# A change to a kernel

A Trainium2 kernel in raw Bass. Each change is traced through the code before it is run; then its result is given, and at the end why.

## The inputs

From the reference program:

~~~python
D_MODEL = 1024
BATCH = 1
SEQ = 512
DEPTH = 1
DEC_BATCH = 8
DEC_SEQ = 8
PAST_LEN = 4096
PAGE_SIZE = 128
MIX_WIDTH = D_MODEL
SGU_WIDTH = MIX_WIDTH // 2
CONV_WIDTH = MIX_WIDTH - SGU_WIDTH
SGU_HEADS = 4
SGU_HEAD_DIM = SGU_WIDTH // SGU_HEADS
CHUNK = 128
CONV_K = 31
MEM_TOKENS = 256
X_HEADS = 4
X_HEAD_DIM = D_MODEL // X_HEADS
FFN_DIM = 4 * D_MODEL
IN_COLS = 2 * SGU_WIDTH + 2 * CONV_WIDTH
EPS = 1e-6
kernel_name = 'hymba_sgu_conformer_macaron_decoder_step'
_drawn_inputs = setup_inputs
def setup_inputs(seed: int = 0) -> dict:
    key = jax.random.key(seed)
    ks = iter(jax.random.split(key, 48))
    def nrm(shape, scale):
        return jax.random.normal(next(ks), shape, jnp.float32) * scale
    def gain(shape):
        return 1.0 + nrm(shape, 0.02)
    L = DEPTH
    d = D_MODEL
    return {
        'x_prompt': nrm((BATCH, SEQ, d), 1.0),
        'x_sample': nrm((DEC_BATCH, DEC_SEQ, d), 1.0),
        'mem_prompt': nrm((BATCH, MEM_TOKENS, d), 1.0),
        'cache_mem_k': nrm((L, DEC_BATCH, MEM_TOKENS, X_HEADS, X_HEAD_DIM), 1.0),
        'cache_mem_v': nrm((L, DEC_BATCH, MEM_TOKENS, X_HEADS, X_HEAD_DIM), 1.0),
        'state_conv': nrm((L, DEC_BATCH, CONV_K - 1, CONV_WIDTH), 0.5),
        'ffn1_g_pre': gain((L, d)),
        'ffn1_w_gate': nrm((L, d, FFN_DIM), d ** -0.5),
        'ffn1_w_up': nrm((L, d, FFN_DIM), d ** -0.5),
        'ffn1_w_down': nrm((L, FFN_DIM, d), FFN_DIM ** -0.5),
        'ffn1_g_post': gain((L, d)),
        'mix_g_pre': gain((L, d)),
        'mix_w_in': nrm((L, d, IN_COLS), d ** -0.5),
        'sgu_ln_g': gain((L, SGU_WIDTH)),
        'sgu_ln_b': nrm((L, SGU_WIDTH), 0.02),
        'sgu_w_s': nrm((L, SGU_HEADS, CHUNK, CHUNK), CHUNK ** -0.5),
        'sgu_b_s': 1.0 + nrm((L, SGU_HEADS, CHUNK), 0.02),
        'conv_w': nrm((L, CONV_K, CONV_WIDTH), CONV_K ** -0.5),
        'conv_b': nrm((L, CONV_WIDTH), 0.02),
        'conv_ln_g': gain((L, CONV_WIDTH)),
        'conv_ln_b': nrm((L, CONV_WIDTH), 0.02),
        'mix_w_out': nrm((L, MIX_WIDTH, d), MIX_WIDTH ** -0.5),
        'mix_g_post': gain((L, d)),
        'mem_g': gain((L, d)),
        'xattn_g_pre': gain((L, d)),
        'xattn_w_q': nrm((L, d, X_HEADS * X_HEAD_DIM), d ** -0.5),
        'xattn_w_k': nrm((L, d, X_HEADS * X_HEAD_DIM), d ** -0.5),
        'xattn_w_v': nrm((L, d, X_HEADS * X_HEAD_DIM), d ** -0.5),
        'xattn_w_o': nrm((L, X_HEADS * X_HEAD_DIM, d), (X_HEADS * X_HEAD_DIM) ** -0.5),
        'xattn_g_post': gain((L, d)),
        'ffn2_g_pre': gain((L, d)),
        'ffn2_w_gate': nrm((L, d, FFN_DIM), d ** -0.5),
        'ffn2_w_up': nrm((L, d, FFN_DIM), d ** -0.5),
        'ffn2_w_down': nrm((L, FFN_DIM, d), FFN_DIM ** -0.5),
        'ffn2_g_post': gain((L, d)),
    }
def setup_inputs(seed=0):
    import zlib
    import numpy as np
    out = dict(_drawn_inputs(seed))
    spreads = {}
    factors = {'ffn1_g_pre': 3.885,
     'ffn1_g_post': 5.909,
     'sgu_ln_g': 8.091,
     'sgu_ln_b': 8.57,
     'sgu_b_s': 4.702,
     'conv_b': 4.197,
     'conv_ln_g': 7.084,
     'conv_ln_b': 8.0,
     'mix_g_post': 4.064,
     'mem_g': 2.911,
     'xattn_g_pre': 4.992,
     'xattn_g_post': 18.973,
     'ffn2_g_pre': 28.985,
     'ffn2_g_post': 47.087}
    for name, (base, spread) in spreads.items():
        noise = np.random.default_rng([zlib.crc32(name.encode()), seed]).standard_normal(out[name].shape)
        drawn = base * np.exp(spread * noise) if base else spread * noise
        out[name] = __import__('jax').numpy.asarray(drawn.astype(out[name].dtype))
    for name, factor in factors.items():
        out[name] = (out[name] * factor).astype(out[name].dtype)
    return out
~~~

## The kernel

This version passes the check below. Parts that the changes do not touch are left out, as marked.

~~~python
from contextlib import ExitStack
import concourse.bass as bass
from concourse import mybir
F32 = mybir.dt.float32
F32R = mybir.dt.float32r
ACT = mybir.ActivationFunctionType
ALU = mybir.AluOpType
AX_X = mybir.AxisListType.X
ds = bass.ds
PARTS = 2
PDT = F32R
PRODUCTS = [(0, 0), (0, 1), (1, 0)]
P = 128
D = 1024
KT = D // P
FFN = 4096
SEQ = 512
NB = 8
DEC = 8
T = SEQ + NB * DEC
HALF = T // 2
FOLD = T // 4
BLOCKS = FFN // D
MEM = 256
MT = MEM // P
HEADS = 4
SGW = 512
CW = 512
CT = CW // P
TAPS = 31
LEFT = TAPS - 1
GLU_S = LEFT + SEQ
GLU_W = GLU_S + NB * (LEFT + DEC)
EPS = 1e-6
TT = 5
JOBS_PER_BLOCK = 3 * KT
SLABS_PER_BLOCK = JOBS_PER_BLOCK // 2
GROUPS = 8
KH = KT // 2
RAW = 2
P1, P5, P6, P2, P7, P4, P3 = range(7)
def token_tile(i):
    return i * P, (P if i < 4 else NB * DEC)
class Plan:
# ... lines 45 to 47 left out
        self.aux = {}
        self.base = {}
    def job_run(self, name, count):
        self.base[name] = (self.jobs, self.n)
        self.jobs += count
        self.n += count
    def use(self, *names):
        for name in names:
            self.aux[name] = (len(self.aux), self.n)
            self.n += 1
def make_plan():
# ... lines 59 to 67 stand in the diff
    pl.job_run("sv0", 1)
    pl.job_run("sv1", 1)
    pl.use("vt0")
# ... lines 71 to 81 left out
    pl.job_run("v0", 4)
    pl.use("cmean", "sg0", "sg1", "cvar", "sg2", "sg3")
# ... lines 84 to 90 stand in the diff
        for b in (2 * i, 2 * i + 1):
            pl.use(f"kta{b}", f"ktb{b}")
# ... lines 93 to 102 left out
def build(nc, a, out):
    pl = make_plan()
# ... lines 105 to 113 left out
    with ctx:
# ... lines 115 to 141 left out
        osm = sb("osm", [P, CW])
        gsm = sb("gsm", [P, CT, NB * DEC])
# ... lines 144 to 151 left out
        raw = sb("raw", [P, RAW, KT, 256])
        rr = views("region_r", [("R", [P, T], F32), ("acc", [P, T], F32)], [("part", [P, 4, HALF], F32)])
        rw = views("region_w", [("wp", [P, 2, PARTS, KT, P], PDT), ("kT", [P, KT, MEM], F32), ("vtok", [P, MT, D], F32)],
# ... lines 155 to 161 stand in the diff
        ra = views("region_a", [("nb", [P, 7, PARTS, KH, HALF], PDT)], [("n", [P, PARTS, KT, T], PDT)],
# ... lines 163 to 168 stand in the diff
                   [("a3", [P, above], F32), ("kring", [P, 3, MT, D], F32)],
                   [("a4", [P, above], F32), ("ytok", [P, TT, D], F32)])
        rm = views("region_mid", [("mid", [P, PARTS, KT, T], PDT)],
# ... lines 172 to 180 left out
        nb, n, pT, kts, vx, vT, ktok = (ra[k] for k in ("nb", "n", "pT", "kts", "vx", "vT", "ktok"))
        mid, prob, k3, qs = rm["mid"], rm["prob"], rm["k3"], rm["qs"]
# ... lines 183 to 185 left out
        xin, memraw, sv, glu, kring, ytok = (ra[k] for k in ("xin", "memraw", "sv", "glu", "kring", "ytok"))
        sq, sil, psm, os_ = (rt[k] for k in ("sq", "sil", "psm", "os"))
# ... lines 188 to 191 left out
        STAGE = {"ffn1": 0, "ffn2": 1}
# ... lines 193 to 198 left out
        B11, B12, B21, B22 = f[:, k1, t1], f[:, k1, t2], f[:, k2, t1], f[:, k2, t2]
        ROOTS = {"plain": (1.0, 0), "half": (4.0, 1), "query": (float(D // HEADS), 2)}
        GAINS = ["ffn1_g_pre", "ffn1_g_post", "mix_g_pre", "mix_g_post", "mem_g", "xattn_g_pre",
                 "xattn_g_post", "ffn2_g_pre", "ffn2_g_post"]
# ... lines 203 to 208 stand in the diff
        loaded = [sem(f"loaded{i}") for i in range(RAW)]
        whi, wlo = sem("whi"), sem("wlo")
# ... lines 211 to 218 left out
        mem_sq, mem_rt, mem_rs, mem_n = (sem(x) for x in ("mem_sq", "mem_rt", "mem_rs", "mem_n"))
        gate_out, gate_scaled, k_stored, v_stored = (sem(x) for x in ("gate_out", "gate_scaled", "k_stored", "v_stored"))
        normed, turned_b, b_hi, b_lo = sem("normed"), sem("turned_b"), sem("b_hi"), sem("b_lo")
# ... lines 222 to 225 left out
        p1_copied, p6_copied, p7_copied, c22_done = (sem(x) for x in ("p1_copied", "p6_copied", "p7_copied", "c22_done"))
        c21_silu, c11_silu, c22_silu = (sem(x) for x in ("c21_silu", "c11_silu", "c22_silu"))
# ... lines 228 to 234 stand in the diff
                sums[f"{s}{i}"] = made
        sums["cmean"] = {"summed": sem("cmean_summed")}
# ... lines 237 to 247 stand in the diff
        taps_scaled, taps_added = sem("taps_scaled"), sem("taps_added")
        mx_ready, rs_ready, p_ready = sem("mx_ready"), sem("rs_ready"), sem("p_ready")
# ... lines 250 to 252 left out
        vs_used, gs_ready = sem("vs_used"), sem("gs_ready")
        stored, y_stored = sem("stored"), sem("y_stored")
        y_turned, y_out_a, y_out_v = (sem(x) for x in ("y_turned", "y_out_a", "y_out_v"))
        def slot(u):
            return slots[u % 4]
# ... lines 258 to 261 left out
        def aux(name):
            return slot(pl.aux[name][1])
        def flat(s):
            return s[:, :, :].rearrange("p a b -> p (a b)")
        def eight(s):
            return flat(s).rearrange("p (t c) -> p t c", c=P)
# ... lines 268 to 275 left out
        def wait_aux(eng, name):
            eng.wait_ge(filled, pl.aux[name][0] + 1)
        def wait_slot(pe, u, plus=0):
            if u >= 4:
                pe.wait_ge(slot_free[u % 4], u // 4 + plus)
        def wait_use_freed(eng, u):
            eng.wait_ge(slot_free[u % 4], u // 4 + 1)
        def wait_freed(eng, name):
            wait_use_freed(eng, pl.aux[name][1])
        def free(ins, u):
            ins.then_inc(slot_free[u % 4], 1)
        def free_aux(ins, name):
            free(ins, pl.aux[name][1])
# ... lines 289 to 307 left out
        def prepared(J):
            return J - sum(j < J for j in KV) - sum(j < J for j in WINOGRAD)
        def two_before(J):
            J -= 2
            while is_kv(J):
                J -= 2
            return J
# ... lines 315 to 422 left out
        def _(pool):
# ... lines 424 to 466 left out
            pool.dma_start(cv_p[0, 0, :, :], sv[:, 3]).then_inc(stored, 16)
            pool.dma_start(cv_s.rearrange("l b s c -> (l b s) c"), sv[0:NB * DEC, 4]).then_inc(stored, 16)
            for name, dst, rows, done in (("ktok", mem_k_o, ktok, k_stored), ("vtok", mem_v_o, vtok, v_stored)):
                for t in range(MT):
                    wait_freed(pool, f"{name}{t}")
                pool.dma_start(dst.rearrange("l b (t p) h d -> p (l b t) (h d)", p=P), rows[:, :, :]).then_inc(done, 16)
            wait_freed(pool, "glup")
            pool.dma_start(cs_p[0, 0, :, :], osm[64:64 + LEFT, :]).then_inc(stored, 16)
# ... lines 475 to 482 stand in the diff
                else:
                    wait_aux(pool, f"ktb{b - 4}")
                dst = kring[:, b % 4] if b % 4 < 3 else k3[:, :, :]
                pool.dma_start(dst, ck[b].rearrange("(t p) d -> p t d", p=P)).then_inc(ld_k[b % 4], 16)
# ... lines 487 to 500 left out
        def _(act):
            def prepare(J, b=0, products=None):
                if isinstance(b, int):
                    J, b = J + JOBS_PER_BLOCK * b, 0
                if is_kv(J) or J >= pl.jobs:
                    return
                s = J // 2
# ... lines 508 to 516 stand in the diff
                if not is_kv(J):
                    prepare(two_behind(J))
                elif name == "v4" and i >= 2:
                    prepare(J + 2)
                act.wait_ge(job_done, J + 1)
                src = slot(u)[:, 0, 0:cols] if cols else slot(u)[:, :, 0:HALF]
                free(nc.scalar.activation(dst if cols else halves(dst), src, ACT.Copy), u)
            def square(name, t, src):
                if t >= 2:
# ... lines 526 to 536 stand in the diff
                act.wait_ge(spread, NORMS.index(name) + 1)
                nc.scalar.activation(R[:, 0:HALF], spread_of(name, 0), ACT.Copy)
                free_aux(nc.scalar.activation(R[:, HALF:T], spread_of(name, 1), ACT.Copy), name)
# ... lines 540 to 543 left out
            def pre_norm(post, pre, g, job, kind="plain", dst=n):
# ... lines 545 to 562 stand in the diff
            def ffn(name, post, beside=None):
                J0, u0 = pl.base[name]
                def b_high(dst, src):
                    nc.scalar.activation(dst, src, ACT.Copy).then_inc(b_hi, 1)
# ... lines 567 to 578 stand in the diff
                        act.wait_ge(job_done, J0 + 4)
                        high(e, sil[:, e])
                def second_pair():
                    for k, (dst, src) in enumerate(((P5, B11), (P7, B12), (P6, B22))):
                        act.wait_ge(turned_b, 4 * STAGE[name] + k + 1)
                        b_high(nb[:, dst, 0], src)
                    for e in range(2):
                        prepare(J0 + 6 + e)
                        act.wait_ge(job_done, J0 + 4 + e + 1)
# ... lines 588 to 654 left out
                def groups(g0, b):
                    for g in range(g0, GROUPS):
                        last, after_up = g == GROUPS - 1, g % 2 == 0 and g > g0
# ... lines 658 to 704 left out
                with act.Fori(1, BLOCKS - 1) as b:
# ... lines 706 to 720 stand in the diff
                act.dma_start(graw[row:row + rows, :], src).then_inc(ld_small, 16)
# ... lines 722 to 737 left out
            def memory_roots():
                act.wait_ge(ld_mem, 16)
                for t in range(MT):
                    if t:
                        act.wait_ge(mem_sq, t)
                    nc.scalar.activation(memjunk, memraw[:, t], ACT.Square, accum_out=mss[:, t:t + 1]).then_inc(mem_sq, 1)
# ... lines 744 to 755 stand in the diff
                prepare(pl.base["glu0"][0] + 4 + e)
            for r in range(2):
# ... lines 758 to 760 left out
                for ct in range(CT):
                    dst = glu[:, ct, GLU_S + 38 * 4 * r:GLU_S + 38 * 4 * (r + 1)].rearrange("p (b k) -> p b k", b=4)[:, :, 0:LEFT]
# ... lines 763 to 768 stand in the diff
                    if ct == 0:
                        wait_freed(act, "state0")
                        wait_freed(act, "state1")
                    if ct >= 2:
                        act.wait_ge(taps_added, ct - 1)
# ... lines 774 to 842 left out
            for t in range(CT):
                act.wait_ge(act_b, t + 1)
                nc.scalar.activation(mid[:, 0, 4 + t], f[:, 4 + t], ACT.Copy).then_inc(mid_hi, 1)
# ... lines 846 to 849 left out
            def rows_turned(name, rows):
                for t in range(MT):
# ... lines 852 to 879 stand in the diff
                                     f[:, t, SEQ:T].rearrange("p (g b k) -> p g b k", g=2, b=4), ACT.Copy).then_inc(qs_ready, 1)
# ... lines 881 to 938 left out
            nc.scalar.activation(ytok[0:NB * DEC, 4], flat(aux("y4"))[0:NB * DEC, :], ACT.Copy).then_inc(y_out_a, 1)
        @block.vector
        def _(dve):
            V = nc.vector
            def prepare(J, b=0):
                if isinstance(b, int):
                    J, b = J + JOBS_PER_BLOCK * b, 0
                if is_kv(J) or J >= pl.jobs:
# ... lines 947 to 954 stand in the diff
                dve.wait_ge(*normed_to(name, "squared", t + 1))
                if t > 1:
                    dve.wait_ge(*normed_to(name, "added", t - 1))
                V.tensor_tensor(acc[:, :], sq[:, 0] if t == 1 else acc[:, :], sq[:, t % 2], ALU.add)\
                    .then_inc(sums[name]["added"], 1)
# ... lines 960 to 978 stand in the diff
                                               op0=ALU.mult, op1=ALU.mult).then_inc(sums[post]["scaled"], 1)
                    if 1 <= t <= KT:
                        dve.wait_ge(*normed_to(post, "scaled", t))
                        V.tensor_tensor(h[:, t - 1], h[:, t - 1], f[:, t - 1], ALU.add).then_inc(sums[post]["done"], 1)
# ... lines 983 to 990 stand in the diff
            def scale_gate(name, e):
                dve.wait_ge(gate_out, GATE0[name] + e + 1)
                V.tensor_tensor(sil[:, e], sil[:, e], R[:, :], ALU.mult).then_inc(gate_scaled, 1)
            def ffn(name, post, g_pre, beside=None):
                J0, u0 = pl.base[name]
                def b_low(k, dst, src):
                    dve.wait_ge(b_hi, 8 * STAGE[name] + k + 1)
                    V.tensor_tensor(dst[:, 1], src, dst[:, 0].bitcast(F32), ALU.subtract).then_inc(b_lo, 1)
# ... lines 999 to 1001 left out
                def multiply(i, e):
                    dve.wait_ge(job_done, J0 + i + 1)
                    free(V.tensor_tensor(halves(sil[:, e]), slot(u0 + i)[:, :, 0:HALF], halves(sil[:, e]), ALU.mult), u0 + i)
                def first_pair():
# ... lines 1006 to 1008 left out
                    for t in range(KT):
                        V.scalar_tensor_tensor(out=f[:, t], in0=h[:, t], scalar=gain[g_pre][t], in1=R[:, :],
# ... lines 1011 to 1024 stand in the diff
                        prepare(J0 + 4 + e)
# ... lines 1026 to 1028 left out
                def second_pair():
                    base = 4 * STAGE[name]
                    dve.wait_ge(b_lo, 8 * STAGE[name] + 4)
                    V.tensor_tensor(B11, B11, B12, ALU.subtract).then_inc(turned_b, 1)
# ... lines 1033 to 1126 left out
                def groups(g0, b):
                    for g in range(g0, GROUPS):
                        last, after_up = g == GROUPS - 1, g % 2 == 0 and g > g0
# ... lines 1130 to 1193 left out
                    down(b)
                last = BLOCKS - 1
# ... lines 1196 to 1203 stand in the diff
                o, m = token_tile(i)
                wait_aux(dve, f"x{i}")
                free_aux(V.tensor_copy(h[:, :, o:o + m], eight(aux(f"x{i}"))[:, :, 0:m]), f"x{i}")
            for i in range(TT):
# ... lines 1208 to 1215 stand in the diff
                dve.wait_ge(mem_rt, 1)
                V.reciprocal(mss, mss).then_inc(mem_rs, 1)
                dve.wait_ge(mem_rs, 1)
# ... lines 1219 to 1230 stand in the diff
                ct = 2 * g + e
                src = slot(u + 2 + e)
                dve.wait_ge(gate_scaled, GATE0[f"glu{g}"] + e + 1)
                dve.wait_ge(job_done, J + 2 + e + 1)
# ... lines 1235 to 1237 left out
                dst = glu[:, ct, GLU_S:GLU_W].rearrange("p (b k) -> p b k", b=NB)[:, :, LEFT:LEFT + DEC]
# ... lines 1239 to 1244 left out
            def conv(pair, beside):
                for e in range(2):
                    wait_use_freed(dve, pl.base[f"glu{pair}"][1] + 2 + e)
                for k in range(TAPS):
                    for step in beside.get(k, ()):
                        step()
                    done = 2 * (pair * TAPS + k)
                    for e in range(2):
                        ct = 2 * pair + e
                        w = convw[:, ct, k:k + 1]
                        dst, src = f[:, 4 + ct, 0:SEQ], glu[:, ct, k:k + SEQ]
# ... lines 1256 to 1317 left out
            for t in range(CT):
                ins = V.scalar_tensor_tensor(out=halves(f[:, 4 + t]), in0=aux("cmean")[:, :, 0:HALF], scalar=-1.0 / CW,
# ... lines 1320 to 1345 left out
            wait_freed(dve, "cvar")
# ... lines 1347 to 1350 left out
            for t in range(CT):
                dve.wait_ge(mid_hi, HI0["mix"] + 4 + t + 1)
                V.tensor_tensor(mid[:, 1, 4 + t], f[:, 4 + t], mid[:, 0, 4 + t].bitcast(F32), ALU.subtract)\
# ... lines 1354 to 1368 stand in the diff
                free_aux(V.tensor_copy(kts[:, b % 2, :, P:2 * P], eight(aux(f"ktb{b}"))), f"ktb{b}")
            def sample_scores(b):
# ... lines 1371 to 1413 left out
            dve.wait_ge(mid_hi, HI0["att"] + KT + 1)
            for g in range(2):
# ... lines 1416 to 1422 stand in the diff
            for i in (1, 3):
                dve.wait_ge(y_turned, 4 + i + 1)
                V.tensor_copy(ytok[:, i, 512:D], aux(f"y{i}")[:, 1, :]).then_inc(y_out_v, 1)
        @block.tensor
        def _(pe):
# ... lines 1428 to 1434 stand in the diff
            def start_job(name, i, b=0):
                J, u = pl.base[name][0] + i, pl.base[name][1] + i
                wait_slot(pe, u, 6 * b)
                pe.wait_ge(wlo, prepared(J) + 1 + b * KT)
                return J, u
            def job(name, i, X, need=None, b=0):
                J, u = start_job(name, i, b)
                for kt in range(KT):
                    if need:
                        need(kt)
                    job_products(J, u, X, kt)
# ... lines 1446 to 1455 left out
            def half_of(tile):
                return lambda part, kt, half: tile[:, part, kt, half * HALF:(half + 1) * HALF]
# ... lines 1458 to 1460 left out
            def turn(name, tiles):
                wait_slot(pe, pl.aux[name][1])
                for dst, src in tiles:
                    m = src.shape[0]
                    ins = pe.transpose(dst, src, ident[0:m, 0:m])
                ins.then_inc(filled, 1)
# ... lines 1467 to 1477 left out
            def sum_tile(name, t, count, src):
                if t == 0:
                    wait_slot(pe, pl.aux[name][1])
                if name == "cmean":
                    for half in range(2):
                        ins = pe.matmul(aux(name)[:, half, 0:HALF], ones[:, :], src[:, half * HALF:(half + 1) * HALF],
                                        start=t == 0, stop=t == count - 1)
                else:
                    ins = fold_in(name, src, t == 0, t == count - 1)
                if t < count - 1:
# ... lines 1488 to 1519 stand in the diff
                def operand(xi, kt, half):
                    k = kt % KH
# ... lines 1522 to 1566 left out
                def block_of(g0, b):
# ... lines 1568 to 1586 left out
                    first = start_job(name, 16, b)
# ... lines 1588 to 1591 left out
                    second = start_job(name, 17, b)
                    down_part(*second, range(0, 6))
                    down_part(*first, range(6, 8))
                    down_part(*second, range(6, 8))
# ... lines 1596 to 1607 stand in the diff
            for i in range(TT):
# ... lines 1609 to 1616 left out
            turn("convw", [(eight(aux("convw"))[:, ct, 0:TAPS], cwraw[:, ct * P:(ct + 1) * P]) for ct in range(CT)])
            pe.wait_ge(ld_ws, 16)
# ... lines 1619 to 1631 stand in the diff
                o, m = token_tile(i)
                pieces.append((flat(aux("rcol"))[0:m, i * P:(i + 1) * P], R[:, o:o + m]))
            wait_freed(pe, "pre2")
            turn("rcol", pieces)
            wait_freed(pe, "mem0")
            wait_freed(pe, "mem1")
# ... lines 1638 to 1673 left out
            for t in range(CT):
                pe.wait_ge(*normed_to("cvar", "squared", t + 1))
                sum_tile("cvar", t, CT, sq[:, t % 2])
# ... lines 1677 to 1697 stand in the diff
            def sample_scores(b):
# ... lines 1699 to 1763 left out
            for half in range(2):
                for kt in range(KT):
                    if half == 0:
                        wait_freed(pe, f"pv{kt}")
                    elif kt == 0:
# ... lines 1769 to 1775 stand in the diff
                job("o", i, half_of(mid))
            sum_squares("post3")
# ... lines 1778 to 1781 left out
            for kt in range(KT):
                pe.wait_ge(*normed_to("post4", "done", kt + 1))
# ... lines 1784 to 1815 left out
~~~

## The check

Each version is built for the chip and then run in the instruction-level simulator with its race detector on. The run must end, and the outputs must be finite and agree with the reference within bounds. A version can fail by a data race, a semaphore race, a deadlock, NaN or inf, wrong values, a read of memory that it has not written, or a refusal by the build. The simulator fills memory that was never written with NaN and refuses most reads of bytes that still belong to an earlier tile. The race detector takes semaphore waits and drains, with what follows from them, as order. Queue order serves between TensorE's matmuls and transposes, except in the row-tile case below; on another engine it does not order a compute instruction's write after an earlier compute instruction's read, whatever the distance. It also counts as data races, when nothing orders them, two engines on one PSUM bank and 32-partition quadrant, reads included; two matmuls from different row tiles of one tiling mode into one bank and quadrant; and two Pool instructions in which different Q7 cores both read or both write the same 16 partitions, the cores being counted from each operand's start partition. A wait on an engine's compute instruction covers its earlier compute instructions. Most reads of SBUF or PSUM bytes last written under another tensor's name are refused, padding included.

## Change 1, to the kernel above

~~~diff
--- before.py
+++ after.py
@@ -59,9 +59,9 @@
     pl = Plan()
     pl.use("x0", "x1", "gains", "x2", "x3", "x4", "convw", "spatial", "pre1")
     pl.job_run("ffn1", BLOCKS * JOBS_PER_BLOCK)
-    pl.use("post1", "mem0", "mem1", "pre2")
+    pl.use("post1", "pre2")
     pl.job_run("glu0", 4)
-    pl.use("state0", "state1")
+    pl.use("state0", "state1", "mem0", "mem1")
     pl.job_run("glu1", 4)
     pl.use("rcol")
     pl.job_run("k0", 2)
@@ -84,7 +84,7 @@
     pl.job_run("v4", 4)
     pl.use("ktok0", "ktok1")
     pl.job_run("out", 8)
-    pl.use("post2", "vtok0", "vtok1", "glup", "glus", "pre3")
+    pl.use("vtok0", "post2", "vtok1", "glup", "glus", "pre3")
     pl.job_run("q", 8)
     for i in range(4):
         pl.use(f"sc{i}")
@@ -155,7 +155,8 @@
                    [("wu", [P, 7, PARTS, KH, P], PDT), ("q13", [P, 2, KH, P], F32)],
                    [("wp_", [P, 2, PARTS, KT, P], PDT), ("b12", [P, PARTS, KH, HALF], PDT)],
                    [("wpv", [P, 2, PARTS, KT, P], PDT), ("v5", [P, MT, D], F32)],
-                   [("wp__", [P, 2, PARTS, KT, P], PDT), ("kT_", [P, KT, MEM], F32), ("memT", [P, KT, MEM], F32)])
+                   [("wp__", [P, 2, PARTS, KT, P], PDT), ("kT_", [P, KT, MEM], F32), ("memT", [P, KT, MEM], F32)],
+                   [("wpx", [P, 2, PARTS, KT, P], PDT), ("mix_x", [P, PARTS, KT, P], PDT)])
         R, acc, part = (rr[k] for k in ("R", "acc", "part"))
         wp, kT, vtok, wu, q13, b12, memT, v5 = (rw[k] for k in ("wp", "kT", "vtok", "wu", "q13", "b12", "memT", "v5"))
         above = PARTS * KT * T
@@ -163,6 +164,8 @@
                    [("pT", [P, 8, SEQ], F32), ("kts", [P, 2, KT, MEM], F32)],
                    [("pT_", [P, 8, SEQ], F32), ("vx", [P, 2, MT, D], F32)],
                    [("vT", [P, KT, MEM], F32), ("ktok", [P, MT, D], F32)],
+                   [("xb", [P, 5 * PARTS * KH * HALF], PDT), ("ffn_x", [P, PARTS, KT, P], PDT)],
+                   [("xc", [P, above], PDT), ("q_x", [P, PARTS, KT, P], PDT)],
                    [("a0", [P, above], F32), ("xin", [P, TT, D], F32)],
                    [("a1", [P, above], F32), ("sv", [P, TT, SGW], F32), ("glu", [P, CT, GLU_W], F32)],
                    [("a2", [P, above], F32), ("memraw", [P, MT, D], F32)],
@@ -203,6 +206,27 @@
         gain = {name: [gvec[:, 8 * i + t:8 * i + t + 1] for t in range(KT)] for i, name in enumerate(GAINS)}
         CV0 = 8 * len(GAINS)
         convb, clg, clb = ([gvec[:, CV0 + 4 * i + t:CV0 + 4 * i + t + 1] for t in range(CT)] for i in range(3))
+        NORMED = {"ffn1": ra["ffn_x"], "glu0": rw["mix_x"], "q": ra["q_x"], "ffn2": ra["ffn_x"]}
+        def weights(J):
+            for name, place in NORMED.items():
+                i = J - pl.base[name][0]
+                if i in (1, 3):
+                    return place
+                if i == 2:
+                    return wp[:, 1]
+            return wp[:, J % 2]
+        def last_user(J):
+            for name in NORMED:
+                i = J - pl.base[name][0]
+                if i == 1 or name == "ffn1" and i in (0, 2):
+                    return None
+                if i == 2:
+                    return J - 3
+                if i == 4:
+                    return J - 4
+                if i == 5:
+                    return J - 3
+            return two_before(J)
         slot_free = [sem(f"slot_free{i}") for i in range(4)]
         job_done = sem("job_done")
         filled = sem("filled")
@@ -228,7 +252,7 @@
         c21_mul, c11_mul, c22_mul = (sem(x) for x in ("c21_mul", "c11_mul", "c22_mul"))
         gated, mid_hi, mid_ready = sem("gated"), sem("mid_hi"), sem("mid_ready")
         sums = {}
-        for s, parts in (("pre", ("squared", "recip", "added", "summed", "hi", "ready")),
+        for s, parts in (("pre", ("squared", "recip", "summed", "hi", "ready")),
                          ("post", ("squared", "recip", "added", "scaled", "done"))):
             made = {x: sem(f"{s}_{x}") for x in parts}
             for i in range(1, 5):
@@ -237,11 +261,11 @@
         sums["cvar"] = {x: sem(f"cvar_{x}") for x in ("squared", "recip", "summed")}
         NORMS = ("pre1", "post1", "pre2", "cvar", "post2", "pre3", "post3", "pre4", "post4")
         rooted, spread = sem("rooted"), sem("spread")
-        PER_NORM = {"squared": KT, "recip": 1, "summed": 3, "hi": KT, "ready": KT, "scaled": KT, "done": KT}
+        PER_NORM = {"squared": KT, "recip": 1, "summed": KT - 1, "hi": KT, "ready": KT, "scaled": KT, "done": KT}
         def normed_to(s, x, count):
             if s[0] != "p":
                 return sums[s][x], count
-            each = (4 if s.startswith("pre") else KT - 2) if x == "added" else PER_NORM[x]
+            each = KT - 2 if x == "added" else PER_NORM[x]
             return sums[s][x], (int(s[-1]) - 1) * each + count
         sv_st, sv_mv, sv_rt, sv_rs, sv_n, sv_b = (sem(x) for x in ("sv_st", "sv_mv", "sv_rt", "sv_rs", "sv_n", "sv_b"))
         conv_step, cc_ready, cn_ready, act_b = (sem(x) for x in ("conv_step", "cc_ready", "cn_ready", "act_b"))
@@ -475,8 +499,10 @@
             wait_freed(pool, "glus")
             pool.dma_start(cs_s[0, :, LEFT - DEC:LEFT, :], osm[0:NB * DEC, :]).then_inc(stored, 16)
             pool.wait_ge(stored, 16 * 5)
-            for b in range(NB):
-                if b < 3:
+            for b in (1, 2, 0, 3, 4, 5, 6, 7):
+                if b == 0:
+                    pool.wait_ge(job_done, pl.base["q"][0] + 4)
+                elif b < 3:
                     pool.wait_ge(job_done, pl.base["out"][0] + 1)
                 elif b == 3:
                     pool.wait_ge(job_done, pl.base["out"][0] + 8)
@@ -508,9 +534,9 @@
                 act.wait_ge(loaded[s % RAW], 16 * (s // RAW + 1) + b * 16 * SLABS_PER_BLOCK // RAW)
                 if products:
                     act.wait_ge(*products)
-                elif J >= 2:
-                    act.wait_ge(job_done, two_before(J) + 1 + b * JOBS_PER_BLOCK)
-                nc.scalar.activation(wp[:, J % 2, 0], raw[:, s % RAW, :, (J % 2) * P:(J % 2 + 1) * P], ACT.Copy)\
+                elif last_user(J) is not None:
+                    act.wait_ge(job_done, last_user(J) + 1 + b * JOBS_PER_BLOCK)
+                nc.scalar.activation(weights(J)[:, 0], raw[:, s % RAW, :, (J % 2) * P:(J % 2 + 1) * P], ACT.Copy)\
                     .then_inc(whi, 1)
             def copy_job(name, i, dst, cols=None):
                 J, u = pl.base[name][0] + i, pl.base[name][1] + i
@@ -526,11 +552,13 @@
                     act.wait_ge(*normed_to(name, "added", max(t - 2, 1)))
                 nc.scalar.activation(sq[:, t % 2] if src.ndim == 2 else halves(sq[:, t % 2]), src, ACT.Square)\
                     .then_inc(sums[name]["squared"], 1)
-            def root(name, n_features, kind="plain"):
+            def root(name, n_features, kind="plain", beside=None):
                 k, col = ROOTS[kind]
                 wait_aux(act, name)
                 nc.scalar.activation(folded[:, :], aux(name)[:, 0, 0:FOLD], ACT.Sqrt, scale=k / n_features,
                                      bias=epst[:, col:col + 1]).then_inc(rooted, 1)
+                if beside:
+                    beside()
                 if name != "cvar":
                     root_spread(name)
             def root_spread(name):
@@ -545,18 +573,17 @@
                 for t in range(KT):
                     if post:
                         act.wait_ge(*normed_to(post, "done", t + 1))
-                    elif t in (0, 3):
-                        prepare(t // 3)
+                    elif t in (0, 2, 4):
+                        prepare(t // 2)
                     nc.scalar.activation(dst[:, 0, t], h[:, t], ACT.Copy, scale=gain[g][t]).then_inc(sums[pre]["hi"], 1)
                     if t >= 2:
-                        act.wait_ge(*normed_to(pre, "added", t // 2))
+                        act.wait_ge(*normed_to(pre, "summed", t - 1))
                     nc.scalar.activation(sq[:, t % 2], h[:, t], ACT.Square).then_inc(sums[pre]["squared"], 1)
-                prepare(pl.base[job][0] + 2)
-                root(pre, D, kind)
+                root(pre, D, kind, lambda: prepare(pl.base[job][0] + 3))
             def gates(name, i, func, ahead=False):
                 J, u = pl.base[name][0] + i, pl.base[name][1] + i
                 for e in range(2):
-                    if e or not ahead:
+                    if not ahead:
                         prepare(J + e + 2)
                     wait_use_freed(act, u + e)
                     nc.scalar.activation(sil[:, e], sil[:, e], func).then_inc(gate_out, 1)
@@ -567,12 +594,13 @@
                 def high(tile, src):
                     nc.scalar.activation(mid[:, 0, tile], src, ACT.Copy).then_inc(mid_hi, 1)
                 def first_pair():
+                    act.wait_ge(normed, KT * STAGE[name] + KH)
+                    b_high(nb[:, P2, 0], B21)
+                    b_high(nb[:, P3, 0], B22)
                     gates(name, 0, ACT.Silu, True)
                     act.wait_ge(normed, KT * (STAGE[name] + 1))
                     b_high(nb[:, P1, 0], B11)
                     b_high(b12[:, 0], B12)
-                    b_high(nb[:, P2, 0], B21)
-                    b_high(nb[:, P3, 0], B22)
                     for e in range(2):
                         prepare(J0 + e + 4)
                         wait_use_freed(act, u0 + 2 + e)
@@ -706,15 +734,19 @@
                     groups(0, b)
                     down(b)
                 groups(0, BLOCKS - 1)
+                behind = J0 + BLOCKS * JOBS_PER_BLOCK
                 for i in range(KT):
-                    prepare(J0 + 16 + i + 2, BLOCKS - 1)
+                    if i < KT - 1:
+                        prepare(J0 + 16 + i + 2, BLOCKS - 1)
                     wait_use_freed(act, u0 + (BLOCKS - 1) * JOBS_PER_BLOCK + 16 + i)
                     square(post, i, f[:, i])
                     if i == 0:
                         warm(ACT.Sqrt)
+                    if i == KT - 2:
+                        prepare(behind + 1)
                     if beside and i == 4:
                         beside()
-                root(post, D, "half")
+                root(post, D, "half", lambda: prepare(behind + 2))
             act.wait_ge(eps_set, 3)
             warm(ACT.Copy)
             for row, rows, src in VECTORS[:6]:
@@ -744,12 +776,6 @@
                 act.wait_ge(mem_sq, MT)
                 nc.scalar.activation(mss, mss, ACT.Sqrt, scale=1.0 / D, bias=epst[:, 0:1]).then_inc(mem_rt, 1)
             ffn("ffn1", "post1", memory_roots)
-            for t in range(MT):
-                wait_aux(act, f"mem{t}")
-                for kt in range(KT):
-                    ins = nc.scalar.activation(memT[:, kt, t * P:(t + 1) * P], eight(aux(f"mem{t}"))[:, kt, :], ACT.Copy,
-                                               scale=gain["mem_g"][kt])
-                free_aux(ins, f"mem{t}")
             pre_norm("post1", "pre2", "mix_g_pre", "glu0")
             gates("glu0", 0, ACT.Sigmoid, True)
             for e in range(2):
@@ -763,6 +789,12 @@
                     src = aux(f"state{r}")[:, 0, ct * P:ct * P + 120].rearrange("p (b k) -> p b k", b=4)
                     ins = nc.scalar.activation(dst, src, ACT.Copy)
                 free_aux(ins, f"state{r}")
+            for t in range(MT):
+                wait_aux(act, f"mem{t}")
+                for kt in range(KT):
+                    ins = nc.scalar.activation(memT[:, kt, t * P:(t + 1) * P], eight(aux(f"mem{t}"))[:, kt, :], ACT.Copy,
+                                               scale=gain["mem_g"][kt])
+                free_aux(ins, f"mem{t}")
             def scale_windows(ct, first, last):
                 if first == 1:
                     wait_use_freed(act, pl.base[f"glu{ct // 2}"][1] + 2 + ct % 2)
@@ -852,28 +884,39 @@
                     wait_aux(act, f"{name}{t}")
                     free_aux(nc.scalar.activation(rows[:, t], flat(aux(f"{name}{t}")), ACT.Copy), f"{name}{t}")
             rows_turned("ktok", ktok)
-            def project(job, post):
+            def project(job, post, beside=None):
+                behind = pl.base[job][0] + KT
                 for t in range(KT):
                     J, u = pl.base[job][0] + t, pl.base[job][1] + t
-                    prepare(J + 2)
+                    if t < KT - 1:
+                        prepare(J + 2)
                     act.wait_ge(job_done, J + 1)
                     square(post, t, slot(u)[:, :, 0:HALF])
                     if t == 0:
                         warm(ACT.Sqrt)
                     free(nc.scalar.activation(halves(f[:, t]), slot(u)[:, :, 0:HALF], ACT.Copy), u)
-                root(post, D)
-            project("out", "post2")
-            rows_turned("vtok", vtok)
-            wait_aux(act, "glup")
-            free_aux(nc.scalar.activation(osm[64:64 + LEFT, :], aux("glup")[0:LEFT, 0, :], ACT.Copy), "glup")
-            wait_aux(act, "glus")
-            free_aux(nc.scalar.activation(osm[0:NB * DEC, :], aux("glus")[0:NB * DEC, 0, :], ACT.Copy), "glus")
+                    if t == KT - 2:
+                        if job == "out":
+                            act.wait_ge(stored, 16 * 3)
+                        prepare(behind + 1)
+                def before_spread():
+                    prepare(behind + 2)
+                    if beside:
+                        beside()
+                root(post, D, beside=before_spread)
+            def rows_of_mix():
+                rows_turned("vtok", vtok)
+                wait_aux(act, "glup")
+                free_aux(nc.scalar.activation(osm[64:64 + LEFT, :], aux("glup")[0:LEFT, 0, :], ACT.Copy), "glup")
+                wait_aux(act, "glus")
+                free_aux(nc.scalar.activation(osm[0:NB * DEC, :], aux("glus")[0:NB * DEC, 0, :], ACT.Copy), "glus")
+            project("out", "post2", rows_of_mix)
             act.wait_ge(k_stored, 16)
             pre_norm("post2", "pre3", "xattn_g_pre", "q", "query")
             warm(ACT.Exp)
             act.wait_ge(qs_zero, 1)
             for t in range(KT):
-                if t:
+                if t >= 2:
                     prepare(pl.base["q"][0] + t + 2)
                 wait_use_freed(act, pl.base["q"][1] + t)
                 nc.scalar.activation(qs[:, t].rearrange("p g (b c) -> p g b c", b=4)[:, :, :, 0:DEC],
@@ -947,8 +990,8 @@
                     return
                 s = J // 2
                 dve.wait_ge(whi, prepared(J) + 1 + b * KT)
-                V.tensor_tensor(wp[:, J % 2, 1], raw[:, s % RAW, :, (J % 2) * P:(J % 2 + 1) * P],
-                                wp[:, J % 2, 0].bitcast(F32), ALU.subtract).then_inc(wlo, 1)
+                V.tensor_tensor(weights(J)[:, 1], raw[:, s % RAW, :, (J % 2) * P:(J % 2 + 1) * P],
+                                weights(J)[:, 0].bitcast(F32), ALU.subtract).then_inc(wlo, 1)
             def add_square(name, t):
                 if t == 0 or t == KT - 1:
                     return
@@ -960,19 +1003,15 @@
             def reciprocal(name):
                 dve.wait_ge(rooted, NORMS.index(name) + 1)
                 V.reciprocal(folded[:, :], folded[:, :]).then_inc(sums[name]["recip"], 1)
-                if name != "cvar":
-                    wait_freed(dve, name)
             def low_part(pre, g, t, dst=n):
                 dve.wait_ge(*normed_to(pre, "hi", t + 1))
                 V.scalar_tensor_tensor(out=dst[:, 1, t], in0=h[:, t], scalar=gain[g][t], in1=dst[:, 0, t].bitcast(F32),
                                        op0=ALU.mult, op1=ALU.subtract).then_inc(sums[pre]["ready"], 1)
-                if t % 2:
-                    dve.wait_ge(*normed_to(pre, "squared", t + 1))
-                    if t > 1:
-                        dve.wait_ge(*normed_to(pre, "summed", t // 2))
-                    V.tensor_tensor(acc[:, :], sq[:, 0], sq[:, 1], ALU.add).then_inc(sums[pre]["added"], 1)
-            def post_norm(post, g, pre=None, gpre=None, dst=n):
+            def post_norm(post, g, pre=None, gpre=None, dst=n, behind=None):
                 reciprocal(post)
+                if behind:
+                    prepare(pl.base[behind][0] + 2)
+                wait_freed(dve, post)
                 for t in range(KT + 2):
                     if t < KT:
                         V.scalar_tensor_tensor(out=f[:, t], in0=f[:, t], scalar=gain[g][t], in1=R[:, :],
@@ -983,8 +1022,9 @@
                     if pre and t >= 2:
                         low_part(pre, gpre, t - 2, dst)
             def pre_sum(pre, job):
-                prepare(pl.base[job][0] + 2)
                 reciprocal(pre)
+                prepare(pl.base[job][0] + 3)
+                wait_freed(dve, pre)
             def take_scaled(dst, J, u):
                 dve.wait_ge(job_done, J + 1)
                 free(V.tensor_tensor(halves(dst), slot(u)[:, :, 0:HALF], halves(R[:, :]), ALU.mult), u)
@@ -1011,14 +1051,13 @@
                                                op0=ALU.mult, op1=ALU.mult).then_inc(normed, 1)
                     take_scaled(sil[:, 0], J0, u0)
                     take_scaled(sil[:, 1], J0 + 1, u0 + 1)
-                    prepare(J0 + 3)
+                    dve.wait_ge(normed, KT * (STAGE[name] + 1))
+                    b_low(0, nb[:, P2], B21)
+                    b_low(1, nb[:, P3], B22)
                     for e in range(2):
                         scale_gate(name, e)
-                    dve.wait_ge(normed, KT * (STAGE[name] + 1))
-                    b_low(0, nb[:, P1], B11)
-                    b_low(1, b12, B12)
-                    b_low(2, nb[:, P2], B21)
-                    b_low(3, nb[:, P3], B22)
+                    b_low(2, nb[:, P1], B11)
+                    b_low(3, b12, B12)
                     for e in range(2):
                         dve.wait_ge(gate_scaled, GATE0[name] + e + 1)
                         multiply(2 + e, e)
@@ -1196,8 +1235,11 @@
                 groups(0, last)
                 for i in range(KT):
                     take_down(i, last)
-                    prepare(J0 + 16 + i + 2, last)
+                    if i < KT - 1:
+                        prepare(J0 + 16 + i + 2, last)
                     add_square(post, i)
+                    if i == KT - 2:
+                        prepare(J0 + BLOCKS * JOBS_PER_BLOCK + 1)
                     if beside and i == 5:
                         beside()
             for i in (1, 3):
@@ -1208,8 +1250,8 @@
                 wait_freed(dve, f"x{i}")
             wait_freed(dve, "gains")
             for t in range(KT):
-                if t in (0, 3):
-                    prepare(t // 3)
+                if t in (0, 2, 4):
+                    prepare(t // 2)
                 low_part("pre1", "ffn1_g_pre", t, mid)
             pre_sum("pre1", "ffn1")
             def memory_rows():
@@ -1219,12 +1261,12 @@
                 for t in range(MT):
                     V.tensor_scalar(memraw[:, t], memraw[:, t], mss[:, t:t + 1], None, ALU.mult).then_inc(mem_n, 1)
             ffn("ffn1", "post1", "ffn1_g_pre", memory_rows)
-            post_norm("post1", "ffn1_g_post", "pre2", "mix_g_pre")
+            post_norm("post1", "ffn1_g_post", "pre2", "mix_g_pre", behind="glu0")
             pre_sum("pre2", "glu0")
             def glu_gate(g, e):
                 J, u = pl.base[f"glu{g}"]
                 take_scaled(sil[:, e], J + e, u + e)
-                if g or e:
+                if g:
                     prepare(J + e + 2)
             def glu_value(g, e):
                 J, u = pl.base[f"glu{g}"]
@@ -1354,15 +1396,18 @@
                     .then_inc(mid_ready, 1)
             def project(job, post):
                 for t in range(KT):
-                    prepare(pl.base[job][0] + t + 2)
+                    if t < KT - 1:
+                        prepare(pl.base[job][0] + t + 2)
                     add_square(post, t)
+                    if t == KT - 2:
+                        prepare(pl.base[job][0] + KT + 1)
             project("out", "post2")
-            post_norm("post2", "mix_g_post", "pre3", "xattn_g_pre")
+            post_norm("post2", "mix_g_post", "pre3", "xattn_g_pre", behind="q")
             pre_sum("pre3", "q")
             for t in range(KT):
                 J, u = pl.base["q"]
                 take_scaled(f[:, t], J + t, u + t)
-                if t:
+                if t >= 2:
                     prepare(J + t + 2)
             def keys_turned(b):
                 wait_aux(dve, f"ktb{b}")
@@ -1416,7 +1461,7 @@
                 ins = V.tensor_tensor(sample_out(1, g), turned_out(g), sample_out(0, g).bitcast(F32), ALU.subtract)
             free_aux(ins, "pvt")
             project("o", "post3")
-            post_norm("post3", "xattn_g_post", "pre4", "ffn2_g_pre", mid)
+            post_norm("post3", "xattn_g_post", "pre4", "ffn2_g_pre", mid, "ffn2")
             pre_sum("pre4", "ffn2")
             ffn("ffn2", "post4", "ffn2_g_pre")
             post_norm("post4", "ffn2_g_post")
@@ -1428,7 +1473,7 @@
             def job_products(J, u, X, kt):
                 for k, (wi, xi) in enumerate(PRODUCTS):
                     for half in range(2):
-                        ins = pe.matmul(slot(u)[:, half, 0:HALF], wp[:, J % 2, wi, kt], X(xi, kt, half),
+                        ins = pe.matmul(slot(u)[:, half, 0:HALF], weights(J)[:, wi, kt], X(xi, kt, half),
                                         start=kt == 0 and k == 0, stop=kt == KT - 1 and k == len(PRODUCTS) - 1)
                 if kt == KT - 1:
                     ins.then_inc(job_done, 1)
@@ -1488,32 +1533,39 @@
                     ins.then_inc(sums[name]["summed"], 1)
                 else:
                     ins.then_inc(filled, 1)
-            def sum_squares(name):
+            def sum_squares(name, first=None, second=None):
                 wait_slot(pe, pl.aux[name][1])
                 pe.wait_ge(*normed_to(name, "added", KT - 2))
                 fold_in(name, acc, True, False)
+                if first:
+                    first()
                 pe.wait_ge(*normed_to(name, "squared", KT))
                 fold_in(name, sq[:, (KT - 1) % 2], False, True).then_inc(filled, 1)
+                if second:
+                    second()
                 spread_out(name)
             def jobs_normed(name, pre, count, src=n):
                 J, u = pl.base[name]
-                for t in range(KT + 2):
-                    if t in (0, 2):
-                        wait_slot(pe, u + t // 2)
+                def part(i, t):
                     if t == 0:
-                        pe.wait_ge(wlo, prepared(J) + 1)
+                        wait_slot(pe, u + i)
+                        pe.wait_ge(wlo, prepared(J + i) + 1)
+                    job_products(J + i, u + i, half_of(src), t)
+                for t in range(KT + 1):
                     if t < KT:
                         pe.wait_ge(*normed_to(pre, "ready", t + 1))
-                        job_products(J, u, half_of(src), t)
-                    if t >= 2 and t % 2 == 0:
-                        pe.wait_ge(*normed_to(pre, "added", t // 2))
-                        sum_tile(pre, t // 2 - 1, KT // 2, acc)
-                    if t == 2:
-                        pe.wait_ge(wlo, prepared(J + 1) + 1)
-                    if t >= 2:
-                        job_products(J + 1, u + 1, half_of(src), t - 2)
+                        part(0, t)
+                    if t:
+                        pe.wait_ge(*normed_to(pre, "squared", t))
+                        sum_tile(pre, t - 1, KT, sq[:, (t - 1) % 2])
+                        part(1, t - 1)
+                    if t >= 4:
+                        part(2, t - 4)
+                part(2, KT - 3)
                 spread_out(pre)
-                for i in range(2, count):
+                part(2, KT - 2)
+                part(2, KT - 1)
+                for i in range(3, count):
                     job(name, i, half_of(src))
             def ffn(name, pre):
                 J0, u0 = pl.base[name]
@@ -1596,12 +1648,14 @@
                     for i in range(2, KT):
                         job(name, 16 + i, half_of(mid), b=b)
                 jobs_normed(name, pre, 4, mid)
-                pe.wait_ge(b_lo, 8 * STAGE[name] + 4)
+                def operand_ready(kt):
+                    if kt in (0, KH):
+                        pe.wait_ge(b_lo, 8 * STAGE[name] + (4 if kt else 2))
                 for i in range(4, 8):
-                    job(name, i, operand)
+                    job(name, i, operand, operand_ready if i == 4 else None)
                 pe.wait_ge(b_lo, 8 * STAGE[name] + 8)
                 block_of(4, 0)
-                with pe.Fori(1, BLOCKS) as b:
+                for b in range(1, BLOCKS):
                     block_of(0, b)
             pe.wait_ge(id_set, 2)
             pe.wait_ge(const_set, 1)
@@ -1619,13 +1673,13 @@
             turn("spatial", [(eight(aux("spatial"))[:, hd, :], wsr[:, hd, :]) for hd in range(4)])
             ffn("ffn1", "pre1")
             sum_squares("post1")
-            for t in range(MT):
-                pe.wait_ge(mem_n, t + 1)
-                turn(f"mem{t}", [(eight(aux(f"mem{t}"))[:, kt, :], memraw[:, t, kt * P:(kt + 1) * P]) for kt in range(KT)])
             jobs_normed("glu0", "pre2", 4)
             pe.wait_ge(ld_st, 16)
             for r in range(2):
                 turn(f"state{r}", [(eight(aux(f"state{r}"))[:, ct, 0:120], straw[:, r, ct * P:(ct + 1) * P]) for ct in range(CT)])
+            for t in range(MT):
+                pe.wait_ge(mem_n, t + 1)
+                turn(f"mem{t}", [(eight(aux(f"mem{t}"))[:, kt, :], memraw[:, t, kt * P:(kt + 1) * P]) for kt in range(KT)])
             jobs("glu1", half_of(n), None, 4)
             pieces = []
             for i in range(TT):
@@ -1677,21 +1731,24 @@
             spatial((2, 3))
             spread_out("cvar")
             memory_jobs("v4", 4)
-            def turn_rows(name, src):
-                for t in range(MT):
-                    turn(f"{name}{t}", [(eight(aux(f"{name}{t}"))[:, ft, :], src[:, ft, t * P:(t + 1) * P]) for ft in range(KT)])
-            turn_rows("ktok", kT)
+            def turn_row(name, src, t):
+                turn(f"{name}{t}", [(eight(aux(f"{name}{t}"))[:, ft, :], src[:, ft, t * P:(t + 1) * P]) for ft in range(KT)])
+            for t in range(MT):
+                turn_row("ktok", kT, t)
             jobs("out", half_of(mid), lambda kt: pe.wait_ge(mid_ready, MID0["mix"] + kt + 1))
-            sum_squares("post2")
-            for e in range(2):
-                wait_use_freed(pe, pl.base["v4"][1] + e)
-                wait_use_freed(pe, pl.base["v4"][1] + 2 + e)
-            turn_rows("vtok", vT)
-            for e in range(4):
-                wait_use_freed(pe, pl.base["glu1"][1] + e)
-            turn("glup", [(aux("glup")[0:LEFT, 0, ct * P:(ct + 1) * P], glu[:, ct, SEQ:SEQ + LEFT]) for ct in range(CT)])
-            pe.wait_ge(gs_ready, 1)
-            turn("glus", [(aux("glus")[0:NB * DEC, 0, ct * P:(ct + 1) * P], gsm[:, ct, :]) for ct in range(CT)])
+            def first_rows():
+                for e in range(2):
+                    wait_use_freed(pe, pl.base["v4"][1] + e)
+                    wait_use_freed(pe, pl.base["v4"][1] + 2 + e)
+                turn_row("vtok", vT, 0)
+            def other_rows():
+                turn_row("vtok", vT, 1)
+                for e in range(4):
+                    wait_use_freed(pe, pl.base["glu1"][1] + e)
+                turn("glup", [(aux("glup")[0:LEFT, 0, ct * P:(ct + 1) * P], glu[:, ct, SEQ:SEQ + LEFT]) for ct in range(CT)])
+                pe.wait_ge(gs_ready, 1)
+                turn("glus", [(aux("glus")[0:NB * DEC, 0, ct * P:(ct + 1) * P], gsm[:, ct, :]) for ct in range(CT)])
+            sum_squares("post2", first_rows, other_rows)
             jobs_normed("q", "pre3", KT)
             for e in range(4):
                 wait_use_freed(pe, pl.base["q"][1] + 4 + e)
@@ -1769,7 +1826,7 @@
                         turn_samples()
                         wait_freed(pe, "pvt")
                     for k, (wi, xi) in enumerate(PRODUCTS):
-                        ins = pe.matmul(slot(u)[:, half, 0:HALF], wp[:, J % 2, wi, kt], mid[:, xi, kt, half * HALF:(half + 1) * HALF],
+                        ins = pe.matmul(slot(u)[:, half, 0:HALF], weights(J)[:, wi, kt], mid[:, xi, kt, half * HALF:(half + 1) * HALF],
                                         start=kt == 0 and k == 0, stop=kt == KT - 1 and k == len(PRODUCTS) - 1)
             ins.then_inc(job_done, 1)
             for i in range(1, KT):
~~~

### Trace

1. Hunks in order.
   - Plan: `mem0/mem1` move behind `state1`, and `vtok0` moves ahead of `post2`.
   - Views `mix_x`, `ffn_x` and `q_x` are added. `weights(J)` and `last_user(J)` choose buffers and waits.
   - `pre_added` goes, and `summed` counts 7 per pre norm.
   - Pool loads keys in the order 1, 2, 0, 3 to 7.
   - ACT `prepare`, `root`, `pre_norm`, `gates`, `first_pair`, `ffn` tail, memory copies and `project` change.
   - DVE prepares, `low_part`, `post_norm` and `b_low` order change.
   - PE `weights`, `sum_squares`, `jobs_normed`, `operand_ready`, an unrolled block loop and the turn order change.

2. Does the plan match PE order? After ffn1, PE issues post1, glu0 with pre2, state0, state1, mem0, mem1, glu1, as planned. For the mixer, vtok0 is turned inside `sum_squares("post2")` before its last fold raises `filled`. Then come vtok1, glup, glus and pre3. Both `filled` and `u//4` follow the plan.

3. Bytes of the new views.
   - `wp` takes 16384, so `mix_x` is 16384..24576 in region_w. It overlaps wu (0..28672), b12 and kT, but not memT (24576 up).
   - In region_a an nb part is 9216 bytes, so `ffn_x` is 46080..54272, inside P4 (index 5). P7 ends at 46080 and P3 starts at 55296.
   - `q_x` is 36864..45056: sv rows 0 to 3, memraw and kring slot 0. `n` ends at 36864.

4. Who last used `mix_x` when glu0 job 1 is written with `last_user` None? ACT writes it at i = 6, after `wait_use_freed` of down job 6. Every read of wu and b12 precedes down job 6 on PE. The DVE low part waits `whi`. kT is written only by the k jobs, after glu0 job 3. Ordered.

5. `ffn_x` in ffn1 covers part of xin (36864..57344). ACT writes at t = 2, after reading h[:, 0] and h[:, 1] over all T, which needs all five token tiles turned. The wait for them is in left-out lines, but the h read itself rests on it. P4 is not in the first pair; `high` waits `job_done, J0 + 4` before the second pair, so job 3 has read `ffn_x`. In ffn2 the older bytes are kring slots, consumed before o.

6. `q_x` over sv: ACT has `act.wait_ge(stored, 16 * 3)`. Can another increment make up 48? cs_p waits for glup and cs_s for glus, both freed by ACT after this wait. The total is five, so the remaining three are cv_p, cv_s and one in left-out lines. 48 then needs all three complete. Key tile 0 overwrites `q_x` only after `job_done >= q + 4`, when job 3 is done. Tiles 1 and 2 start at 45056, beyond it.

7. `last_user` by hand.
   - i = 2 uses wp[:, 1], last read by base-1, which is J-3.
   - i = 3 reuses the place of job 1, J-2.
   - i = 4 uses wp[:, 0] after job 0, J-4.
   - i = 5 uses wp[:, 1] after job 2, J-3.
   - i = 0 takes base-2.
   
   In the later ffn blocks only i of 16 and above are ordinary jobs, so a symbolic b meets no special case.

8. Prepare order on both engines.
   - ffn1: 0, 1, 2 at t = 0, 2, 4, then 3 in the root, then 4, 5.
   - glu0: +0 and +1 at i = 6, +2 after post1's root, +3 after pre2's, +4 and +5 after the gate.
   - q: +0, +1 at t = 6, +2, +3, then t + 2 from t = 2. ffn2 likewise.
   
   DVE matches each. `rooted` is raised before `beside`, so the DVE reciprocal does not wait on the prepare. Behind ffn2, `J >= pl.jobs` returns.

9. `jobs_normed` trips. At t = 1 PE folds tile 0 before part(1, 0) waits for wlo; ACT prepares job 1 at its t = 2 before waiting for summed 1. At t = 4 part(2, 0) needs job 2, which ACT prepares after needing only summed 2. At t = 8 part(1, 7) finishes job 1 before `spread_out`, so the +3 prepare can pass. Part 2 covers 0..4, then 5, 6, 7. No cycle.

10. PSUM: jobs u, u+1, u+2 and the norm at u-1 take all four slots. u-2 is post1, glus or post3, freed before. For ffn1 it is `spatial`, whose release is in left-out lines. Accumulations sit in separate slots, so no start flag clears another group's bits; the Trainium skill's PSUM page limits that clearing to one bank and its quadrants.

11. sq: ACT overwrites sq[t % 2] after `summed >= t - 1`, which covers tile t-2. With 7 per norm, the last tile raises `filled`, awaited by the root. The tile-6 DVE read of a post norm is covered by the `done` wait. acc is no longer written by pre norms.

12. Post2: ACT does the root, prepares +2, then `rows_of_mix`. glus needs the slot of vtok0, freed there by ACT. PE reaches `spread_out` afterwards and ACT then copies the spread. vT is read before `n` overwrites it, and vtok frees precede `pre_norm`.

13. Memory turns after glu0: memraw (36864..45056) meets neither `n` nor glu (from 47104). mem0's slot is that of glu0 job 2, freed by the DVE value step. sv is written later.

14. `first_pair`: ACT waits `normed` for KH tiles, then reads B21 and B22 with index k2. Are those tiles 0..3? DVE writes f in order t = 0..7. The slices k1 and k2 are in left-out lines. `operand_ready` wants only P2 and P3 at kt = 0 and P1, b12 at KH, which fits k2 being the first half. Were k2 tiles 4 to 7, this would be a data race. The printed lines agree with one another. Indices of b_hi and b_lo match in the new order P2, P3, P1, b12, and P3 meets no live byte.

15. The unrolled block loop passes integers into the same waits: `plus=6*b` and `b*KT`. Nothing printed objects.

16. No fault follows from the printed lines. The riskiest new accesses are the early reads of B21/B22, closed by `normed >= KH` with k2 the first half, and `q_x` over sv, closed by the `stored` wait. The forecast is a pass, with a race as the alternative.

Verdict before the run: it passes the check (chance of passing: 75 in 100).

### Result

The version passed the check. It also gave the right result on a Trainium2 chip.

## Why change 1 passed

A near version failed with a data race:

~~~text
PsumBankConflict: PSUM bank conflict (core 0): Activation READ(slot0) and the earlier PE WRITE(slot0) both use PSUM bank 0, partitions 0-31, and nothing orders them: the earlier instruction is PE instruction #5811 and engine Activation is only synchronized with PE instructions through #5810.
Prior Instruction I-12102 :  PE Matmult wait:S[post_squared]>=16 out=[dt.float32@slot0_set:[[1024, 32], [1, 144]]] in=[dt.float32@sq_set+576:[[1152, 128], [1, 144]], dt.float32@ones_set:[[128, 128], [1, 32]]] start_tensor_calc=False stop_tensor_calc=True tile_size=(128, 32) tile_position=(0, 0) 
[cut]
~~~

From that version to this one:

~~~diff
--- before.py
+++ after.py
@@ -85,5 +85,5 @@
     pl.use("ktok0", "ktok1")
     pl.job_run("out", 8)
-    pl.use("post2", "vtok0", "vtok1", "glup", "glus", "pre3")
+    pl.use("vtok0", "post2", "vtok1", "glup", "glus", "pre3")
     pl.job_run("q", 8)
     for i in range(4):
~~~

The change issues the first vtok transpose inside `sum_squares("post2", first_rows, other_rows)`, before the last square is folded in. `filled` is one count in plan order, and `wait_aux` waits for `pl.aux[name][0] + 1`. The plan must therefore list names in PE's issue order; this rule comes from the code. `pl.use("vtok0", "post2", "vtok1", "glup", "glus", "pre3")` does so, and post2's count is reached only by its final `fold_in(...).then_inc(filled, 1)`.

The near version kept `"post2", "vtok0"`. The vtok0 turn, issued first, then raised `filled` to post2's count, and ACT's `root` could read the slot before the final fold. The message shows this: an Activation read of slot0 against a PE matmult with `wait:S[post_squared]>=16` (8 for norm 1 plus 8 for post2) and `stop_tensor_calc=True`. ACT was synchronized only through #5810, likely the last transpose of vtok0; the fold is #5811.

The order also sets slots. With post2 first, glus, four uses later, would need post2's slot, which ACT frees only after waiting for glus: likely a deadlock next (not run). As planned, glus takes vtok0's slot.

The trace in hindsight. Step 2 decided it: it compared the plan with PE's order and placed vtok0 "before its last fold raises `filled`". Step 12 closed the slot side. Neither followed the swapped order to the early ACT read. Step 14 guessed which tiles `k1` and `k2` name; steps 5, 6 and 10 leaned in part on left-out lines (the xin wait, one `stored` increment, the release of `spatial`). The pass settles those doubts for the simulator, and the correct chip result agrees without proving each order. The final step's choice of riskiest access, B21/B22 and `q_x`, passed over the plan order that the near run shows to be fragile.

To carry over. When a change moves a PE turn ahead of the instruction that completes another use, and both raise one shared counter, check that the plan lists them in the new issue order. Check also that no use needs a slot whose release waits for that same use.
